# A change to a kernel

A Trainium2 kernel in Tile. Each change is traced through the code before it is run; then its result is given, and at the end why.

## The reference

~~~python
import jax, jax.numpy as jnp
from jax import lax
import numpy as np
D_MODEL = 4096
BATCH = 1
SEQ = 256
DEPTH = 1
N_BRANCHES = 2
POOL_WIDTH = D_MODEL // 2
CONV_WIDTH = D_MODEL // 2
POOL_WINDOWS = (2, 4, 8, 16)
N_POOL_GROUPS = len(POOL_WINDOWS)
POOL_GROUP_DIM = POOL_WIDTH // N_POOL_GROUPS
CONV_K = 3
NORM_EPS = 1e-6
SPLIT_SIZES = (POOL_WIDTH, POOL_WIDTH, CONV_WIDTH, CONV_WIDTH, CONV_WIDTH, CONV_WIDTH,
               N_BRANCHES * D_MODEL)
PROJ_WIDTH = sum(SPLIT_SIZES)
SPLIT_POINTS = tuple(int(v) for v in np.cumsum(SPLIT_SIZES)[:-1])
kernel_name = "hybrid_pool_shortconv_gated_merge"
def rmsnorm(x, w):
    xf = x.astype(jnp.float32)
    y = xf * lax.rsqrt(jnp.mean(xf * xf, axis=-1, keepdims=True) + NORM_EPS)
    return (y * w.astype(jnp.float32)).astype(x.dtype)
def causal_multiscale_pool(u, pool_w, pool_scale):
    b, s, _ = u.shape
    ug = u.reshape(b, s, N_POOL_GROUPS, POOL_GROUP_DIM).astype(jnp.float32)
    cs = lax.cumsum(ug, axis=1)
    cs_pad = jnp.concatenate([jnp.zeros((b, 1, N_POOL_GROUPS, POOL_GROUP_DIM), jnp.float32), cs], axis=1)
    t1 = jnp.arange(1, s + 1, dtype=jnp.float32)
    pooled = []
    for g, w in enumerate(POOL_WINDOWS):
        upper = cs_pad[:, 1:, g]
        lower = jnp.concatenate([jnp.zeros((b, w - 1, POOL_GROUP_DIM), jnp.float32),
                                 cs_pad[:, : s + 1 - w, g]], axis=1)
        count = jnp.minimum(t1, jnp.float32(w))[None, :, None]
        pooled.append((upper - lower) / count - ug[:, :, g])
    pooled = jnp.stack(pooled, axis=2).astype(u.dtype)
    mixed = jnp.einsum('bsgc,gcd->bsgd', pooled, pool_w)
    return mixed.reshape(b, s, POOL_WIDTH) * pool_scale
def causal_gated_shortconv(u, b_gate, c_gate, conv_w, conv_b):
    s = u.shape[1]
    v = c_gate * u
    vpad = jnp.pad(v, ((0, 0), (CONV_K - 1, 0), (0, 0)))
    y = conv_b + sum(conv_w[k] * vpad[:, k:k + s] for k in range(CONV_K))
    return b_gate * y
def setup_inputs(seed: int = 0) -> dict:
    key = jax.random.key(seed)
    ks = jax.random.split(key, 11)
    d = D_MODEL
    x = jax.random.normal(ks[0], (BATCH, SEQ, d), jnp.float32)
    norm_w = 1.0 + 0.02 * jax.random.normal(ks[1], (DEPTH, d), jnp.float32)
    w_in = jax.random.normal(ks[2], (DEPTH, d, PROJ_WIDTH), jnp.float32) * d ** -0.5
    pool_w = jax.random.normal(ks[3], (DEPTH, N_POOL_GROUPS, POOL_GROUP_DIM, POOL_GROUP_DIM), jnp.float32) * POOL_GROUP_DIM ** -0.5
    pool_scale = 1.0 + 0.1 * jax.random.normal(ks[4], (DEPTH, POOL_WIDTH), jnp.float32)
    conv_w = jax.random.normal(ks[5], (DEPTH, CONV_K, CONV_WIDTH), jnp.float32) * CONV_K ** -0.5
    conv_b = 0.02 * jax.random.normal(ks[6], (DEPTH, CONV_WIDTH), jnp.float32)
    gate_b = 0.02 * jax.random.normal(ks[7], (DEPTH, N_BRANCHES, d), jnp.float32)
    w_branch = jax.random.normal(ks[8], (DEPTH, N_BRANCHES, POOL_WIDTH, d), jnp.float32) * POOL_WIDTH ** -0.5
    w_out = jax.random.normal(ks[9], (DEPTH, d, d), jnp.float32) * d ** -0.5
    final_norm_w = 1.0 + 0.02 * jax.random.normal(ks[10], (d,), jnp.float32)
    return {"x": x, "norm_w": norm_w, "w_in": w_in, "pool_w": pool_w,
            "pool_scale": pool_scale, "conv_w": conv_w, "conv_b": conv_b,
            "gate_b": gate_b, "w_branch": w_branch, "w_out": w_out,
            "final_norm_w": final_norm_w}
def reference(x, norm_w, w_in, pool_w, pool_scale, conv_w, conv_b, gate_b, w_branch, w_out, final_norm_w):
    b, s, d = x.shape
    for l in range(DEPTH):
        h = rmsnorm(x, norm_w[l])
        proj = jnp.einsum('bsd,de->bse', h, w_in[l])
        u_p, z_p, u_c, b_c, c_c, z_c, g_logit = jnp.split(proj, SPLIT_POINTS, axis=-1)
        y_pool = causal_multiscale_pool(u_p, pool_w[l], pool_scale[l]) * jax.nn.silu(z_p)
        y_conv = causal_gated_shortconv(u_c, b_c, c_c, conv_w[l], conv_b[l]) * jax.nn.silu(z_c)
        ys = jnp.stack([y_pool, y_conv], axis=2)
        br = jnp.einsum('bsnc,ncd->bsnd', ys, w_branch[l])
        gates = jax.nn.sigmoid(g_logit.reshape(b, s, N_BRANCHES, d) + gate_b[l])
        merged = jnp.sum(gates * br, axis=2)
        x = x + jnp.einsum('bsd,de->bse', merged, w_out[l])
    return rmsnorm(x, final_norm_w)
_drawn_inputs = setup_inputs
def setup_inputs(seed=0):
    import zlib
    import numpy as np
    out = dict(_drawn_inputs(seed))
    spreads = {}
    factors = {'norm_w': 3.857, 'conv_b': 40.237, 'gate_b': 8.0, 'final_norm_w': 8.125, 'pool_scale': 8.0}
    for name, (base, spread) in spreads.items():
        noise = np.random.default_rng([zlib.crc32(name.encode()), seed]).standard_normal(out[name].shape)
        drawn = base * np.exp(spread * noise) if base else spread * noise
        out[name] = __import__('jax').numpy.asarray(drawn.astype(out[name].dtype))
    for name, factor in factors.items():
        out[name] = (out[name] * factor).astype(out[name].dtype)
    return out
~~~

## The kernel

This version passes the check below. Parts that the changes do not touch are left out, as marked.

~~~python
from collections import deque
from contextlib import ExitStack
import concourse.bass as bass
import concourse.tile as tile
from concourse import mybir
from concourse.masks import make_identity
from concourse._compat import with_exitstack
F32 = mybir.dt.float32
F32R = mybir.dt.float32r
BF16 = mybir.dt.bfloat16
AF = mybir.ActivationFunctionType
ALU = mybir.AluOpType
P = 128
T = 256
D = 4096
HALF = D // 2
NU = 1024
NH = 512
EPS = 1e-6
WINDOWS = (2, 4, 8, 16)
KB = 256
NP_X, NS_X = 9, 7
NB = 1
NP_Y, NS_Y = 6, 2
RING = 60
NRAW = 3
AHEAD = 3
TICK = 6
WARM, WARM_1, WARM_2 = 10, 6, 0
DIRECT_LAST = (0, 1)
PACE = 5
TAIL = 3
@with_exitstack
def hybrid_block(ctx: ExitStack, tc: tile.TileContext, x, x_t, norm_t, w_in, pool_w, pool_scale,
                 conv_t, gate_b, w_branch, w_out, final_norm_w, out):
    nc = tc.nc
    xf, of = x[0], out[0]
    win, wbr, wout, pw = w_in, w_branch, w_out, pool_w
    pin = tc.keep_in_program_order
    def act(dst, src, func=AF.Copy, **kw):
        return pin(nc.scalar.activation(dst, src, func, **kw))
    def tt(dst, a, b, op):
        return pin(nc.vector.tensor_tensor(out=dst, in0=a, in1=b, op=op))
    def mul(dst, a, b):
        return tt(dst, a, b, ALU.mult)
    def add(dst, a, b):
        return tt(dst, a, b, ALU.add)
    def sub(dst, a, b):
        return tt(dst, a, b, ALU.subtract)
    def stt(dst, a, s, b, op0, op1, **kw):
        return pin(nc.vector.scalar_tensor_tensor(out=dst, in0=a, scalar=s, in1=b, op0=op0, op1=op1, **kw))
    def load(dst, src):
        return pin(nc.sync.dma_start(dst, src))
    def move(dst, src):
        return pin(nc.gpsimd.dma_start(dst, src))
    const = ctx.enter_context(tc.tile_pool(name="const", bufs=1))
    PSUM = bass.MemoryType.PSUM
    psum = ctx.enter_context(tc.tile_pool(name="psum", bufs=1, space=PSUM))
    dram = ctx.enter_context(tc.tile_pool(name="dram", bufs=1, space=bass.MemoryType.DRAM))
    def sb(name, shape, dt=F32):
        return const.tile(shape, dt, name=name)
    arena = sb("arena", [P, (4 * NP_X + 7 * NS_X + 2 * NB) * KB], F32R)
    ring = sb("ring", [P, RING * KB], F32R)
    raw = sb("raw", [P, NRAW, 2 * NU])
    R = sb("R", [P, 2, NU])
    E = sb("E", [P, 2, NU])
    Y = sb("Y", [P, 2, NU])
    V = sb("V", [P, 2, NH])
# ... lines 69 to 72 left out
    par_n = sb("par_n", [P, 32])
    par = sb("par", [P, 64])
    rin = sb("rin", [P, 2])
    rout = sb("rout", [P, 2])
    ossq = sb("ossq", [P, 2, 6])
    PE0 = psum.tile([P, 2, NH], F32, name="sums0")
    PE1 = [psum.tile([P, NH], F32, name=f"sums1{n}") for n in range(2)]
    PF = [psum.tile([P, NH], F32, name=f"shared{i}") for i in range(4)]
    gates_d = dram.tile([2, 4, P, 2, NU], F32, name="gates_d")
    y_d = dram.tile([2, 2, P, 4, 2, T], F32, name="y_d")
    m_d = dram.tile([4, P, 4, 2, T], F32, name="m_d")
    z_d = dram.tile([2, P, 2, NU], F32, name="z_d")
    o_d = dram.tile([3, P, 2, NU], F32, name="o_d")
    xrows = xf.rearrange("(t p) d -> p t d", p=P)
    xhome = (R, E, Y, R)
    def xc(a, b=None):
        q = flat(xhome[a // 4])[:, a % 4 * 2 * T:((b or a + 1) - 1) % 4 * 2 * T + 2 * T]
        return q if b else q.rearrange("p (k c) -> p k c", k=2)
    def load_x(a, b, queue=None):
        pin((queue or nc.sync).dma_start(xc(a, b), x_t[:, a:b].rearrange("p q k c -> p (q k c)")))
    def flat(q):
        return q.rearrange("p o c -> p (o c)")
    place = {}
    def replace_by(name):
        if place:
            place["stack"].close()
        place["stack"] = stack = ExitStack()
        ctx.enter_context(stack)
        return stack.enter_context(tc.tile_pool(name=name, bufs=1))
    op = replace_by("opening")
    diag, ones, std = (op.tile([P, P], F32, name=n) for n in ("diag", "ones", "std"))
    rbc = op.tile([P, T], F32, name="rbc")
    warm = V[:, 0, 0:P].bitcast(BF16)
    def p_slot(i):
        return arena[:, 4 * KB * i:4 * KB * (i + 1)].rearrange("p (a k t c) -> p a k t c", a=2, k=2, t=2)
    def s_slot(i):
        n = 9 if i < NB else 7
        o = (4 * NP_X + 7 * i + 2 * min(i, NB)) * KB
        return arena[:, o:o + n * KB].rearrange("p (a o c) -> p a o c", a=2, o=n)
    def sp_slot(i):
        o = (4 * NP_X + 7 * i + 2 * min(i, NB)) * KB
        return arena[:, o:o + 4 * KB].rearrange("p (a k t c) -> p a k t c", a=2, k=2, t=2)
    Q3, Q5, Q6, Q7, A12, A22, A11, A21 = range(8)
    class Operand:
        def __init__(self, kind, view, region):
            self.kind, self.view, self.region = kind, view, region
            self.ready = False
    busy = {}
    class Ring:
        def __init__(self, size):
            self.size, self.head, self.live = size, 0, []
        def alloc(self, n):
            at = self.head if self.head + n <= self.size else 0
            for a, m, _, _ in self.live:
                if at < a + m and a < at + n:
                    return None
            if at == 0 and self.head + n > self.size and any(a >= self.head for a, *_ in self.live):
                return None
            block = [at, n, 0, n]
            self.live.append(block)
            self.head = at + n
            return block
        def release(self, block, n):
            block[2] += n
            while self.live and self.live[0][2]:
                first = self.live[0]
                first[0] += first[2]
                first[1] -= first[2]
                first[2] = 0
                if first[1]:
                    break
                self.live.pop(0)
    rg = Ring(RING)
    def piece(block, off, n):
        o = (block[0] + off) * KB
        return ring[:, o:o + n * KB]
    class Step:
        def __init__(self, unit, kind, src=None, op=None, **kw):
            self.unit, self.kind, self.src, self.op = unit, kind, src, op
            self.__dict__.update(kw)
            self.raw = None
            self.ending = False
            self.pre, self.post, self.first = [], [], []
        def micros(self):
# ... lines 157 to 180 left out
                def sums(_):
                    add(tv, q[:, 0:1].to_broadcast([P, 2, NH]), q[:, 1:3])
                def direct(block):
                    self.bd = block
                    d = piece(block, 0, 12).rearrange("p (i a n) -> p i a n", i=3, a=2)
                    self.dh, self.dl = d[:, :, 0], d[:, :, 1]
                    act(self.dh, q[:, 1:4])
                    add(q[:, 0], tv[:, 0], q[:, 2])
                    sub(self.dl, q[:, 1:4], self.dh.bitcast(F32))
                    add(q[:, 1], q[:, 0], q[:, 3])
                def t13(block):
                    self.b13 = block
                    t = piece(block, 0, 8).rearrange("p (i a n) -> p i a n", i=2, a=2)
                    self.h13, self.l13 = t[:, :, 0], t[:, :, 1]
                    act(self.h13, tv)
                    sub(self.l13, tv, self.h13.bitcast(F32))
                def t24(block):
                    self.b24 = block
                    t = piece(block, 0, 8).rearrange("p (i a n) -> p i a n", i=2, a=2)
                    self.h24, self.l24 = t[:, :, 0], t[:, :, 1]
                    act(self.h24, q[:, 0:2])
                    sub(self.l24, q[:, 0:2], self.h24.bitcast(F32))
                return self.pre + self.post + [(0, None, sums), (12, None, direct), (8, None, t13), (8, None, t24)]
            if self.kind == "B":
                def parts(block):
                    self.block = block
                    self.h = piece(block, 0, 8).rearrange("p (t n) -> p t n", t=2)
                    self.l = piece(block, 8, 8).rearrange("p (t n) -> p t n", t=2)
                    act(self.h, R)
                    sub(self.l, R, self.h.bitcast(F32))
                return [(16, lambda: self.unit.flags.get("base"), parts)]
            if self.kind == "M":
                g = self.g
                e = E.rearrange("p a n -> p (a n)")[:, g * 1024:(g + 1) * 1024].rearrange(
                    "p (k t) -> p k t", k=4)
                def weights(block):
                    self.bw = block
                    self.h = piece(block, 0, 8).rearrange("p (k n) -> p k n", k=4)
                    self.l = piece(block, 8, 8).rearrange("p (k n) -> p k n", k=4)
                    q = r.rearrange("p (k n) -> p k n", k=4)
                    act(self.h, q)
                    sub(self.l, q, self.h.bitcast(F32))
                def pooled(block):
                    self.ba = block
                    self.ah = piece(block, 0, 4).rearrange("p (k t) -> p k t", k=4)
                    self.al = piece(block, 4, 4).rearrange("p (k t) -> p k t", k=4)
                    act(self.ah, e)
                    sub(self.al, e, self.ah.bitcast(F32))
                return [(16, None, weights), (8, lambda: self.unit.flags.get(f"pooled{g}"), pooled)]
        def groups(self):
            gs = []
            if self in steps[0:2]:
                for n in range(2):
                    order = ((0, 0), (1, 0), (0, 1), (1, 1), (2, 0), (2, 1)) if self is steps[0] and n == 0 else (
                        [(i, k) for i in range(3) for k in range(2)])
                    for i, k in order:
                            for t in range(2):
                                ah, al = self.op.standing(k, t)
                                h, l = self.h[n][:, k], self.l[n][:, k]
                                gs.append([("E", t, n), [((ah, h), (al, h), (ah, l))[i]], None])
                    gs[-1][2] = [(self.blocks[n], 8)]
            elif self.kind == "P":
                order = [(t, n) for n in self.halves for t in self.toks]
                if self.ending:
                    order = [(t, n) for t in self.toks for n in self.halves]
                for t, n in order:
                    mm = []
                    for k in range(2):
                        ah, al = self.op.standing(k, t)
                        h, l = self.h[n][:, k], self.l[n][:, k]
                        mm += [(ah, h), (ah, l), (al, h)]
                    gs.append([("E", t, n), mm, None])
                    if self.final and t == self.toks[-1]:
                        gs[-1][2] = [(self.blocks[n], 8)]
            elif self.kind == "S":
                prods = {"M1": (A11, self.dh, self.dl, 0, ("F", 0, 0)),
                         "N3": (Q3, self.dh, self.dl, 1, ("E", 0, 0)),
                         "M2": (A12, self.dh, self.dl, 2, ("E", 0, 1)),
# ... lines 259 to 266 left out
                for nm in order:
# ... lines 268 to 272 left out
                    done = left[id(block)] == block[3]
                    gs.append([bank, mm, [(block, block[3] if self.closing else 4)] if done or not self.closing else None])
            return gs
    class Unit:
        def __init__(self, name, src, seq, ops, epi, scaled=False, before=None, dst=None):
            self.name, self.scaled, self.before, self.epi, self.dst = name, scaled, before, epi, dst or R
            self.flags = {}
            self.halves = False
            self.steps = []
            for kind, i in seq:
                if kind in "PS":
                    self.steps.append(Step(self, kind, src(i), ops[i],
                                           toks=(0, 1), halves=(0, 1), final=True, closing=False))
                elif kind == "B":
                    self.steps.append(Step(self, "B", band=i))
# ... lines 288 to 304 left out
        def closed(self, *banks):
            return all(self.seen.get(b, 0) == self.total.get(b, 0) for b in banks)
    SHARED = [("F", t, n) for t in range(2) for n in range(2)]
    def bank_of(b):
        kind, t, n = b
        return PF[2 * t + n] if kind == "F" else PE1[n] if t else PE0[:, n]
    def shared(i):
        return PF[i]
    def evacuate(u, t):
        dst = E if u.s else u.dst
        kw = dict(scale=rin[:, t:t + 1]) if u.scaled else {}
        if t == 0:
            act(dst[:, t], PE0.rearrange("p n c -> p (n c)"), **kw)
        else:
            for n in range(2):
                act(dst[:, t, n * NH:(n + 1) * NH], PE1[n], **kw)
    def joins(u):
        u.flags["joined"] = True
        def q(t, n):
            return u.dst[:, t, n * NH:(n + 1) * NH]
        def first():
            act(q(0, 1), shared(0))
            add(q(1, 0), q(0, 1), shared(3))
        return [first, lambda: add(q(1, 1), q(1, 0), shared(2)), lambda: sub(q(0, 0), shared(1), q(1, 0)),
                lambda: sub(q(1, 0), q(0, 0), shared(2))]
    def join(u):
        for f in joins(u):
            f()
    def halves(fn):
        return [lambda t=t: fn(t) for t in range(2)]
    def combine(u):
        d = u.dst
        if u.s:
            if not u.flags.get("joined"):
                join(u)
            if u.halves:
                queue.extend(halves(lambda t: add(d[:, t], d[:, t], E[:, t])))
            else:
                add(d, d, E)
        u.flags["base"] = True
    def transposes(src, done):
        items = []
        for j in range(4):
            def f(j=j):
                for i in range(2):
                    for t in range(2):
                        c = (2 * j + i) * P
                        pin(nc.tensor.transpose(shared(j)[:, i * T + t * P:i * T + (t + 1) * P],
                                                src[:, t, c:c + P], ident))
                done(j)
            items.append(f)
        return items
    def pairs(items):
        return [lambda a=a, b=b: (a(), b()) for a, b in zip(items[::2], items[1::2])]
    def put(dst, src):
        for k in range(2):
            move(dst[:, :, 1 - k], src.rearrange("p (q k) t -> p q k t", k=2)[:, :, k])
    def chan(tile_):
        return tile_.rearrange("p a n -> p (a n)").rearrange("p (b t) -> p b t", t=T)
    def bankview(j):
        return shared(j).rearrange("p (b t) -> p b t", t=T)
    def gap(n):
        return [None] * n
    def sigmoid_mul():
        return gap(4) + [lambda: act(E, R, AF.Sigmoid)] + gap(1) + [lambda: mul(R, R, E)]
    units = []
    def make_ops(np_, ns_, p_regions, s_regions):
        ops = []
        for i in range(np_):
            r = p_regions[i]
            v = p_slot(r[1]) if r[0] == "p" else sp_slot(r[1])
            ops.append(Operand("P", v, r))
        for i in range(ns_):
            ops.append(Operand("S", s_slot(s_regions[i][1]), s_regions[i]))
        return ops
    def standing_p(o):
        return lambda k, t: (o.view[:, 0, 1 - k, t], o.view[:, 1, 1 - k, t])
    def standing_s(o, places):
        return lambda k, t: (o.view[:, 0, places[k][t]], o.view[:, 1, places[k][t]])
# ... lines 384 to 387 left out
    y_ops = [make_ops(NP_Y, NS_Y, pl[n * NP_Y:(n + 1) * NP_Y], [("s", NB + n * NS_Y + i) for i in range(NS_Y)])
             for n in range(2)]
    m_ops = make_ops(NP_X, NS_X, [("p", i) for i in range(NP_X)], [("s", i) for i in range(NS_X)])
    def in_place(o):
        return Operand("P", sp_slot(o.region[1]), o.region)
    y_last = [y_ops[n][:NP_Y] + [in_place(o) for o in y_ops[n][NP_Y:]] for n in range(2)]
    all_ops = list(dict.fromkeys(x_ops + y_ops[0] + y_ops[1] + y_last[0] + y_last[1] + m_ops))
    for o in all_ops:
        o.standing = standing_p(o)
    def direct_at(i):
        return 7 if i < NP_X + NB else 0
# ... lines 399 to 403 left out
    def sequence(np_, ns_):
        ps, ss = list(range(np_)), list(range(np_, np_ + ns_))
        seq = [("P", ps.pop(0)) for _ in range(np_ - max(ns_ - 1, 0) if ns_ else np_)]
        while ss:
            seq.append(("S", ss.pop(0)))
            if ps:
                seq.append(("P", ps.pop(0)))
        return seq
    def spread_sequence(ns_, first=1, last=1):
        n = NP_X + NS_X
        ps, ss = list(range(n - ns_)), list(range(n - ns_, n))
        at = {first + (2 * i + 1) * (n - first - last) // (2 * ns_) for i in range(ns_)}
        return [("S", ss.pop(0)) if i in at else ("P", ps.pop(0)) for i in range(n)]
    few = NS_X - NB
    def late_sequence(ns_):
        n = NP_X + NS_X
        ps, ss = list(range(n - ns_)), list(range(n - ns_, n))
        seq = [("P", ps.pop(0)) for _ in range(n - 2 * ns_ + 1)]
        while ss:
            seq.append(("S", ss.pop(0)))
            if ps:
                seq.append(("P", ps.pop(0)))
        return seq
    seq_even = spread_sequence(NS_X)
    seq_late = late_sequence(few)
    seq_turned = spread_sequence(NS_X, 5)
    seq_0 = [("P", i) for i in range(NP_X + NS_X)]
    seq_y = sequence(NP_Y, NS_Y)
    seq_yp = [("P", i) for i in range(ny)]
    def in_unit(name, col, epi, seq=None, **kw):
        def src(i):
            return win[col // NU, i]
        units.append(Unit(name, src, seq or seq_late, x_ops, epi, scaled=True, **kw))
        return units[-1]
    def conv_units(c, first=False):
        base = 2 * HALF + c * NU
        def c_epi(u):
            items = gap(1) + [lambda: mul(R, R, Y)] + gap(8)
            def taps(j):
                v, y = bankview(j), chan(Y)
                for i in range(2):
                    b = 2 * j + i
                    kb = 8 * c + b
                    act(y[:, b], v[:, i], AF.Identity, scale=par[:, 32 + kb:33 + kb], bias=par[:, 48 + kb:49 + kb])
                for i in range(2):
                    b = 2 * j + i
                    kb = 8 * c + b
                    for s in (1, 2):
                        col = 16 * (2 - s) + kb
                        stt(y[:, b, s:], v[:, i, 0:T - s], par[:, col:col + 1], y[:, b, s:], ALU.mult, ALU.add)
            for f in transposes(R, taps):
                items += [f, None]
            return items
        def gate(j):
            y = chan(Y)[:, 2 * j:2 * j + 2]
            mul(y, bankview(j), y)
        def z_epi(u):
            return sigmoid_mul() + [lambda: move(z_d[c], R)]
        def b_epi(u):
            return [lambda: move(E, z_d[c])] + gap(6) + [lambda: mul(R, R, E)] + gap(4) + transposes(R, gate) + [
                lambda: put(y_d[1, c], chan(Y))]
        in_unit(f"cu{c}", base, lambda u: [], seq=seq_0 if first else seq_turned, dst=Y)
        in_unit(f"cc{c}", base + 2 * HALF, c_epi, seq=seq_even if c else None)
        in_unit(f"cz{c}", base + 3 * HALF, z_epi)
        in_unit(f"cb{c}", base + HALF, b_epi, seq=seq_even)
    def pool_units(c):
        def z_epi(u):
            return sigmoid_mul() + [
                lambda: move(E[:, 0], pool_scale[0, None, c * NU:(c + 1) * NU].to_broadcast([P, NU]))
            ] + gap(5) + [lambda: mul(Y, R, E[:, 0:1].to_broadcast([P, 2, NU]))]
        in_unit(f"pz{c}", HALF + c * NU, z_epi, seq=None if c else seq_turned)
        in_unit(f"pu{c}", c * NU, lambda u: [])
        return units[-1]
    def make_bands(c):
        if c == 0:
            pool = replace_by("bands")
            place.update(bands=pool.tile([P, 2, T], F32R, name="bands"), edge=pool.tile([P, 2, P], F32R, name="edge"))
            for t in range(16):
                pin(nc.gpsimd.memset(ic[:, t:t + 1], 1.0 / (t + 1)))
        bands, edge = place["bands"], place["edge"]
        for g in range(2):
            w = WINDOWS[2 * c + g]
            fb = flat(sa[:, 2 * g:2 * g + 2])
            pin(nc.gpsimd.memset(fb[:, 0:P], 1.0))
            pin(nc.gpsimd.affine_select(out=fb[:, 0:P], in_=fb[:, 0:P], pattern=[[-1, P]], base=0,
                                        channel_multiplier=1, compare_op=ALU.is_ge, fill=0.0))
            pin(nc.gpsimd.affine_select(out=fb[:, 0:P], in_=fb[:, 0:P], pattern=[[1, P]], base=w - 1,
                                        channel_multiplier=-1, compare_op=ALU.is_ge, fill=0.0))
            pin(nc.vector.tensor_reduce(out=cnt[:, g:g + 1], in_=fb[:, 0:P], axis=mybir.AxisListType.X, op=ALU.add))
            pin(nc.gpsimd.memset(fb, 1.0))
            pin(nc.gpsimd.affine_select(out=fb, in_=fb, pattern=[[1, T]], base=0, channel_multiplier=-1,
                                        compare_op=ALU.is_ge, fill=0.0))
            pin(nc.gpsimd.affine_select(out=fb, in_=fb, pattern=[[-1, T]], base=w - 1, channel_multiplier=1,
                                        compare_op=ALU.is_ge, fill=0.0))
            stt(edge[:, g], ident, -float(w), fb[:, 0:P], ALU.mult, ALU.add)
            pin(nc.vector.tensor_scalar(out=cnt[:, g:g + 1], in0=cnt[:, g:g + 1], scalar1=-1.0, scalar2=None,
                                        op0=ALU.mult))
            stt(bands[:, g, 0:P], ident, cnt[:, g:g + 1], fb[:, 0:P], ALU.mult, ALU.add)
            pin(nc.vector.tensor_copy(bands[:, g, P:T], fb[:, P:T]))
    def band_sums(st):
        c = st.band
        for b in range(8):
# ... lines 506 to 508 left out
            bands, edge = place["bands"], place["edge"]
            pin(nc.tensor.matmul(o, st.h[:, 0, cs], bands[:, g], start=True, stop=False))
            pin(nc.tensor.matmul(o, st.l[:, 0, cs], bands[:, g], start=False, stop=False))
            pin(nc.tensor.matmul(o[:, P:T], st.h[:, 1, cs], edge[:, g], start=False, stop=False))
            pin(nc.tensor.matmul(o[:, P:T], st.l[:, 1, cs], edge[:, g], start=False, stop=True))
        rg.release(st.block, 16)
        e = chan(E)
        for i in range(2):
            w = WINDOWS[2 * c + i]
            for j in (2 * i, 2 * i + 1):
                act(e[:, 2 * j:2 * j + 2], bankview(j), scale=1.0 / w)
                mul(e[:, 2 * j:2 * j + 2, 0:w - 1], bankview(j)[:, :, 0:w - 1],
                    ic[:, None, 0:w - 1].to_broadcast([P, 2, w - 1]))
            st.unit.flags[f"pooled{i}"] = True
    def mix(st):
        g = st.g
        for t in range(2):
            o = shared(2 * g + t)
            ts = slice(t * P, (t + 1) * P)
            for k in range(4):
                for i, (a, b) in enumerate(((st.ah, st.h), (st.ah, st.l), (st.al, st.h))):
                    pin(nc.tensor.matmul(o, a[:, k, ts], b[:, k], start=(k, i) == (0, 0), stop=(k, i) == (3, 2)))
        rg.release(st.bw, 16)
        rg.release(st.ba, 8)
        cs = slice(g * NH, (g + 1) * NH)
        for t in range(2):
            mul(R[:, t, cs], shared(2 * g + t), Y[:, t, cs])
        if g == 1:
            c = st.c
            def copy(j):
                act(chan(E)[:, 2 * j:2 * j + 2], bankview(j))
            queue.extend(gap(3) + transposes(R, copy) + [lambda: put(y_d[0, c], chan(E))])
    def gate_unit(n, c, before=None):
        def start():
            if before:
                before()
            move(Y[:, 0], gate_b[0, n, None, c * NU:(c + 1) * NU].to_broadcast([P, NU]))
        def epi(u):
            return gap(1) + halves(lambda t: add(R[:, t], R[:, t], Y[:, 0])) + gap(3) + [
                lambda: act(R, R, AF.Sigmoid), lambda: move(gates_d[n, c], R)]
        seq = {(0, 0): seq_late, (1, 3): spread_sequence(few)}.get((n, c), seq_even)
        u = in_unit(f"g{n}_{c}", 6 * HALF + n * D + c * NU, epi, seq=seq, before=start)
        u.halves = True
        return u
    def branch_unit(n, c):
        def epi(u):
            if n == 0:
                return gap(2) + [lambda: mul(Y, R, Y)]
            items = [lambda: move(E, gates_d[n, c])] + gap(7)
            def copy(j):
                act(chan(Y)[:, 2 * j:2 * j + 2], bankview(j))
            return items + [lambda: mul(R, R, E), None, lambda: add(R, R, Y)] + gap(5) + pairs(
                transposes(R, copy)) + [
                lambda: c < 3 and put(m_d[c], chan(Y)), lambda: merged.update({c: now[0] + (STORED if c < 3 else 0)})]
        def src(i):
            return wbr[n, c, i]
        direct = c == 3 and n in DIRECT_LAST
        units.append(Unit(f"b{n}_{c}", src, seq_yp if direct else seq_y, y_last[n] if direct else y_ops[n], epi,
                          before=None if n else lambda: move(Y, gates_d[n, c])))
        return units[-1]
    merged = {}
    def out_unit(c):
        cs = slice(c * NU, (c + 1) * NU)
        def start():
            move(Y[:, 0], final_norm_w[None, cs].to_broadcast([P, NU]))
        def epi(u):
            def square():
                for t in range(2):
                    act(E[:, t], R[:, t], AF.Square, accum_out=ossq[:, t, c:c + 1])
            return [lambda: move(E, xrows[:, :, cs])] + gap(10) + halves(lambda t: add(R[:, t], R[:, t], E[:, t])) + gap(3) + [
                square] + halves(lambda t: mul(R[:, t], R[:, t], Y[:, 0])) + [lambda: move(o_d[c], R)]
        def src(i):
            return wout[c, i]
        seq = seq_even if c else seq_late
        if c == 3:
            seq = spread_sequence(NS_X, 1, TAIL)
        units.append(Unit(f"o{c}", src, seq, m_ops, epi, before=start))
        units[-1].halves = True
        return units[-1]
    def fill_p(o, src):
        act(o.view[:, 0], src)
        sub(o.view[:, 1], src, o.view[:, 0].bitcast(F32))
        o.ready = True
    def sums_s(q, parts):
        a12, a22, a11, a21 = parts
        sub(q[:, Q5], a21, a22)
        sub(q[:, Q6], q[:, Q5], a11)
        sub(q[:, Q7], a11, a21)
        add(q[:, Q3], a12, q[:, Q6])
    def fill_s(o, parts, groups):
        sums_s(sa, parts)
# ... lines 600 to 609 left out
        o.ready = True
    def fill_direct(o, src):
        if o.kind == "P":
            for k in range(2):
                act(o.view[:, 0, 1 - k], src[:, k])
            for k in range(2):
                sub(o.view[:, 1, 1 - k], src[:, k], o.view[:, 0, 1 - k].bitcast(F32))
            o.ready = True
        else:
            fill_s(o, [src[:, 1, 0], src[:, 1, 1], src[:, 0, 0], src[:, 0, 1]], [(A12, src[:, 1]), (A11, src[:, 0])])
    stages = [sa[:, 4:8]]
    class Fill:
        def __init__(self, o, src, free, ready):
            self.o, self.free, self.ready, self.src = o, free, ready, src
            self.at = self.st = None
        def fetch(self, st):
            self.at, self.st = now[0], st
            move(flat(st), self.src)
        def fill(self):
            if self.o.kind == "P":
                fill_p(self.o, self.st.rearrange("p (k t) c -> p k t c", k=2))
            else:
                fill_s(self.o, [self.st[:, k] for k in range(4)], [(A12, self.st)])
    class Direct:
        def __init__(self, o, src, free, ready):
            self.o, self.free, self.ready, self.src = o, free, ready, src
            self.at, self.st = None, None
        def fill(self):
            fill_direct(self.o, self.src)
    fills = deque()
    now, filled, units_done = [0], [0], [False]
    LANDING, STORED = 6, 7
    def pop_fill(force=False):
# ... lines 643 to 653 left out
        if st is not None and to_come:
            nxt = next((f for f in to_come if f.free()), None if used else to_come[0])
            if nxt is not None:
                nxt.fetch(st)
    def later(o, src, free, ready):
        fills.append(Fill(o, src, free, ready))
    conv_units(0, first=True)
# ... lines 661 to 679 left out
        seq = psteps[0:3] + [b] + psteps[3:5] + ms + psteps[5:7]
# ... lines 681 to 698 left out
    last = units[-1]
    assert all(s.kind == "P" for s in last.steps[-TAIL:])
    tail = last.steps[-TAIL:]
    for u in units:
        u.steps[-1].ending = True
    def uses(o):
        return sum(1 for s in steps if s.op is o)
    for o in all_ops:
        o.left = uses(o)
    def freed(prev):
        return lambda: prev is None or prev.left == 0
    by_region = {o.region: o for o in x_ops}
    pin(nc.vector.memset(warm, 0.0))
    make_identity(nc, ident)
    pin(nc.gpsimd.memset(ones, 1.0))
    def warm_up(n):
        for _ in range(n):
            pin(nc.tensor.matmul(shared(3)[:, 0:2 * P], warm[:, 0:P], warm, start=True, stop=True))
    warm_up(WARM)
    pin(nc.scalar.dma_start(par_n, norm_t))
    pin(nc.vector.memset(rout, 0.0))
    act(rout, rout)
    sums_x = shared(2)[:, 0:2]
    def rstd():
        m, d = sb("mean", [P, 2]), sb("dev_x", [P, 2])
        pin(nc.vector.tensor_scalar(out=m, in0=sums_x, scalar1=1.0 / D, scalar2=EPS, op0=ALU.mult, op1=ALU.add))
        act(d, m, AF.Sqrt)
        pin(nc.vector.reciprocal(out=rin, in_=d))
        mul(m, m, rin)
        stt(m, m, -0.5, rin, ALU.mult, ALU.mult)
        stt(rin, m, 1.5, rin, ALU.add, ALU.mult)
    sq = sa.rearrange("p o c -> p (o c)")
    def square(c):
        src = xc(2 * c, 2 * c + 2)
        if c == 0:
            act(sq, src, AF.Square)
        else:
            act(flat(V), src, AF.Square)
            add(sq, sq, flat(V))
        if c == 7:
            add(sq[:, 0:2 * T], sq[:, 0:2 * T], sq[:, 2 * T:])
    def sum_squares():
        for t in range(2):
            for k in range(2):
                pin(nc.tensor.matmul(sums_x[:, t:t + 1], sq[:, k * T + t * P:k * T + (t + 1) * P], ones[:, 0:1],
                                     start=k == 0, stop=k == 1))
    def diagonals():
        for t, q in enumerate((diag, std)):
            pin(nc.vector.tensor_scalar(out=q, in0=ident, scalar1=rin[:, t:t + 1], scalar2=None, op0=ALU.mult))
    def spread():
        for t, q in enumerate((diag, std)):
            pin(nc.tensor.matmul(shared(2)[:, t * P:(t + 1) * P], ones, q, start=True, stop=True))
    def spread_out():
        pin(nc.vector.tensor_copy(rbc, shared(2)[:, 0:T]))
        pin(nc.vector.reciprocal(out=std, in_=rbc[:, 0:P]))
    def col(p, k):
        return par_n[:, 2 * p + k:2 * p + k + 1]
    def x_direct(p):
        o = x_ops[p]
        b = xc(p)
        for part in range(2):
            for k in range(2):
                q = b[:, k].rearrange("p (t c) -> p t c", t=2)
                if o.kind == "P":
# ... lines 763 to 770 left out
                else:
                    stt(l, q, col(p, k), h.bitcast(F32), ALU.mult, ALU.subtract)
        o.ready = True
    def x_sums(p):
        d = direct_at(p)
        h, l = (x_ops[p].view[:, part].bitcast(F32) for part in range(2))
        add(sa[:, A12:A12 + 2], h[:, A12:A12 + 2], l[:, A12:A12 + 2])
        add(sa[:, A11:A11 + 2], h[:, d:d + 2], l[:, d:d + 2])
        both = sa[:, A12:A12 + 4].rearrange("p (k t) c -> p k (t c)", k=2)
        mul(both, both, rbc[:, None].to_broadcast([P, 2, T]))
        sums_s(sa, [sa[:, i] for i in (A12, A22, A11, A21)])
        mul(sa[:, Q3], sa[:, Q3], std)
    def x_parts(p):
        o = x_ops[p]
        for a, b in ((0, 4), (A11, A21)):
            act(o.view[:, 0, a:b], sa[:, a:b])
        for a, b in ((0, 4), (A11, A21)):
            sub(o.view[:, 1, a:b], sa[:, a:b], o.view[:, 0, a:b].bitcast(F32))
    def before(i, fn, *args):
        steps[i].pre.append((0, None, lambda _: fn(*args)))
    def after(i, fn, *args):
        steps[i].post.append((0, None, lambda _: fn(*args)))
    def at(i, fn, *args):
        steps[i].first.append(lambda: fn(*args))
    squares = {2: 0, 3: 1, 4: 2, 5: 3, 6: 4, 7: 5, 8: 6, 9: 7}
    seconds = {14: 10, 15: 11, 16: 12, 17: 13, 19: 14, 21: 15, 28: 9}
    n0 = len(units[0].steps)
    for i in range(1, n0):
        before(i, x_direct, i)
    for i, c in squares.items():
        after(i, square, c)
    before(6, load_x, 12, 16)
    before(6, move, par, conv_t)
    at(10, sum_squares)
    at(10, rstd)
    at(10, diagonals)
    at(10 + 1, spread)
    at(10 + 1, spread_out)
    for i, p in seconds.items():
        before(i, x_sums, p)
        after(i, x_parts, p)
    before(33, make_bands, 0)
    loaded = [s for s in steps if s.src is not None]
    for i, s in enumerate(loaded):
        s.load_index = i
    state = dict(limit=0, nl=0, np=0, micros=None, prepared=0, now=0, mm=0)
    queue = deque()
    def issue_load(s):
        i = s.load_index
        r = raw[:, i % NRAW]
        if s.kind == "M":
            load(r.rearrange("p (k n) -> p k n", k=4), s.src)
        elif i == 0:
            q = r.rearrange("p (k n) -> p k n", k=2)
            load(q[:, 0, 0:NH], s.src[:, 0, 0:NH])
            load_x(0, 1)
            load(q[:, 1, 0:NH], s.src[:, 1, 0:NH])
            load(q[:, :, NH:NU], s.src[:, :, NH:NU])
        else:
            load(r.rearrange("p (k n) -> p k n", k=2), s.src)
        s.raw = r
    x_with = {0: (1, 2), 1: (2, 4), 3: (4, 6), 4: (6, 8), 5: (8, 10), 6: (10, 12)}
    def pump():
        while True:
            moved = False
            nl = state["nl"]
            if nl < len(loaded) and (nl < NRAW or loaded[nl - NRAW].prepared):
                issue_load(loaded[nl])
                state["nl"] += 1
                if nl in x_with:
                    load_x(*x_with[nl])
                moved = True
            i = state["np"]
            if i < len(steps) and i <= state["limit"]:
                s = steps[i]
                if s.src is None or s.raw is not None:
                    if state["micros"] is None:
                        state["micros"] = deque(s.micros())
                    if state["micros"]:
                        size, guard, fn = state["micros"][0]
                        if guard is None or guard():
                            block = rg.alloc(size) if size else True
                            if block is not None:
                                state["micros"].popleft()
                                fn(block)
                                moved = True
                    if not state["micros"]:
                        s.prepared = True
                        state["micros"] = None
                        state["np"] += 1
                        moved = True
            if not moved:
                return
    for s in steps:
        s.prepared = False
    def tick():
        if queue:
            f = queue.popleft()
            if f:
                f()
        pop_fill()
    def multiply(u, st, group):
        b, mm, release = group
        ps = bank_of(b)
        for lhs, rhs in mm:
            n = u.seen.get(b, 0)
            pin(nc.tensor.matmul(ps, lhs, rhs, start=n == 0, stop=n == u.total[b] - 1))
            u.seen[b] = n + 1
        for block, n in release or ():
            rg.release(block, n)
        state["mm"] += len(mm)
    def after_group(u, b):
        if b[0] == "E" and u is not last:
            t = b[1]
            if u.closed(("E", t, 0), ("E", t, 1)) and not u.flags.get(f"e{t}"):
                u.flags[f"e{t}"] = True
                evacuate(u, t)
        while state["mm"] >= TICK:
            state["mm"] -= TICK
            tick()
        state["limit"] = state["now"] + min(AHEAD, state["now"] + 1)
        pump()
    pump()
    warm_up(WARM_1)
    def order_of(seq):
        return [i for _, i in seq]
    def queue_fills():
        owner = dict(by_region)
        def place_of(o):
            prev, owner[o.region] = owner[o.region], o
            return freed(prev)
        def from_y(n, o, i):
            later(o, y_d[n, i // 4][:, i % 4].rearrange("p k t -> p (k t)"), place_of(o), lambda: n == 0 or units_done[0])
        def from_m(o, i):
            c = i // 4
            if c < 3:
                later(o, m_d[c][:, i % 4].rearrange("p k t -> p (k t)"), place_of(o),
                      lambda: c in merged and now[0] >= merged[c])
            else:
                src = chan(Y)[:, 2 * (i % 4):2 * (i % 4) + 2].rearrange("p k (t c) -> p k t c", t=2)
                fills.append(Direct(o, src, place_of(o), lambda: 3 in merged))
        for n in range(2):
            for i in order_of(seq_y):
                from_y(n, y_ops[n][i], i)
        for n in DIRECT_LAST:
            for i in range(NP_Y, ny):
                from_y(n, y_last[n][i], i)
        for i in order_of(seq_late):
            from_m(m_ops[i], i)
    def run_step(u, st):
        if st.kind == "B":
            band_sums(st)
            state["mm"] += 10
            after_group(u, ("F", 0, 0))
            return
        if st.kind == "M":
            mix(st)
            state["mm"] += 24
            after_group(u, ("F", 0, 0))
            return
        for f in st.first:
            f()
        while not st.op.ready:
            pop_fill(True)
        gs = st.groups()
        for i, g in enumerate(gs):
            multiply(u, st, g)
            if i == len(gs) - 1:
                st.op.left -= 1
            if st is not steps[0] or i >= len(gs) // 2 - 1:
                after_group(u, g[0])
            if st is steps[0] and i == len(gs) // 2 - 1:
                warm_up(WARM_2)
    for u in units:
        if u is units[units.index(last_x) + 1]:
            units_done[0] = True
        if u.name == "pu1":
            make_bands(1)
        if u is last_x:
            stages.append(replace_by("more").tile([P, 4, P], F32, name="sb"))
# ... lines 951 to 953 left out
        for st in u.steps:
# ... lines 955 to 960 left out
            pump()
            if u.before and st is u.steps[len(u.steps) * 3 // 4]:
                assert not queue, u.name
                u.before()
# ... lines 965 to 973 left out
    def unpark(c):
        i = last_raw + c
        parked[c] = raw[:, i % NRAW].rearrange("p (t n) -> p t n", t=2)
        load(parked[c], o_d[c])
# ... lines 978 to 1004 left out
    pre, pre_h, var_h, dev = (sb(name, [P, 2]) for name in ("pre", "pre_h", "var_h", "dev"))
    def ts(dst, a, s1, s2, op0, op1=ALU.bypass):
        pin(nc.vector.tensor_scalar(out=dst, in0=a, scalar1=s1, scalar2=s2, op0=op0, op1=op1))
    def finish_half(t, n):
        w = NH // (1 + n)
        for i in range(1 + n):
            cs = slice(n * NH + i * w, n * NH + (i + 1) * w)
            add(R[:, t, cs], bank_of(("E", t, n))[:, i * w:(i + 1) * w], R[:, t, cs])
            act(V[:, n, i * w:(i + 1) * w], R[:, t, cs], AF.Square, accum_out=ossq[:, t, 3 + n + i:4 + n + i])
        if n == 0:
            mul(E[:, t, 0:NH], R[:, t, 0:NH], Y[:, 0, 0:NH])
    def finish(t):
        q, h, r, s, v = (a[:, t:t + 1] for a in (pre, pre_h, rout, dev, var_h))
        part = ossq[:, t, 5:6]
        pin(nc.vector.tensor_reduce(out=q, in_=ossq[:, t:t + 1, 0:5], axis=mybir.AxisListType.X, op=ALU.add))
        ts(h, q, -0.5 / D, -0.5 * EPS, ALU.mult, ALU.add)
        ts(q, q, 1.0 / D, EPS, ALU.mult, ALU.add)
        act(s, part, AF.Sqrt, scale=1.0 / D, bias=q)
        ts(v, part, -0.5 / D, h, ALU.mult, ALU.add)
        pin(nc.vector.reciprocal(out=r, in_=s))
        ts(v, v, r, r, ALU.mult, ALU.mult)
        ts(r, v, 1.5, r, ALU.add, ALU.mult)
        for c, queue_ in ((0, nc.sync), (1, nc.scalar), (2, nc.sync), (3, nc.sync)):
            if c == 1:
                act(parked[c][:, t], parked[c][:, t], scale=r)
            elif c == 0:
                for n in range(2):
                    v = parked[c][:, t, n * NH:(n + 1) * NH]
                    pin(nc.vector.tensor_scalar(out=v, in0=v, scalar1=r, scalar2=None, op0=ALU.mult))
                    pin(queue_.dma_start(of[t * P:(t + 1) * P, n * NH:(n + 1) * NH], v))
                continue
            elif c == 2:
                pin(nc.vector.tensor_scalar(out=parked[c][:, t], in0=parked[c][:, t], scalar1=r, scalar2=None, op0=ALU.mult))
            else:
                pin(nc.vector.tensor_scalar(out=E[:, t, 0:NH], in0=E[:, t, 0:NH], scalar1=r, scalar2=None, op0=ALU.mult))
                stt(E[:, t, NH:NU], R[:, t, NH:NU], r, Y[:, 0, NH:NU], ALU.mult, ALU.mult)
            pin(queue_.dma_start(of[t * P:(t + 1) * P, c * NU:(c + 1) * NU], E[:, t] if c == 3 else parked[c][:, t]))
    for t in range(2):
        for ns in ((0, 1),) if t == 0 else ((0,), (1,)):
            for st in tail:
                st.toks, st.halves, st.final = (t,), ns, (t, ns[-1]) == (1, 1)
                while not st.op.ready:
                    pop_fill(True)
                for g in st.groups():
                    multiply(last, st, g)
            for n in ns:
                finish_half(t, n)
        finish(t)
_OUTS = [((1, 256, 4096), "float32")]
def _layout(i):
    import numpy as _np
    def by_step(w, pairs, units):
        return w.reshape(pairs, 2, P, units, NU).transpose(3, 0, 2, 1, 4)
    return {
        "x": i["x"],
        "x_t": i["x"][0].T.reshape(D // T, 2, P, T).transpose(2, 0, 1, 3),
        "norm_t": i["norm_w"][0].reshape(-1, P).T,
        "w_in": by_step(i["w_in"][0], D // T, -1),
        "pool_w": i["pool_w"][0].reshape(4, 4, P, NH).transpose(0, 2, 1, 3),
        "pool_scale": i["pool_scale"],
        "conv_t": _np.concatenate([i["conv_w"][0].reshape(-1, P), i["conv_b"][0].reshape(-1, P)]).T,
        "gate_b": i["gate_b"],
        "w_branch": _np.stack([by_step(w, HALF // T, -1) for w in i["w_branch"][0]]),
        "w_out": by_step(i["w_out"][0], D // T, -1),
        "final_norm_w": i["final_norm_w"],
    }
def kernel(**inputs):
    import numpy as _np
    import concourse.bacc as _bacc
    import concourse.tile as _tile
    from concourse import mybir as _mybir
    from concourse.bass_utils import run_bass_kernel_spmd as _run
    nc = _bacc.Bacc("TRN2", target_bir_lowering=False, num_devices=1)
    arrays, args = {}, []
    for name, a in _layout({n: _np.asarray(a) for n, a in inputs.items()}).items():
        a = _np.ascontiguousarray(a)
        arrays[f"in_{name}_dram"] = a
        args.append(nc.dram_tensor(f"in_{name}_dram", a.shape, _mybir.dt.from_np(a.dtype), kind="ExternalInput").ap())
    for i, (shape, dtype) in enumerate(_OUTS):
        dt = _mybir.dt.from_np(_np.dtype(dtype))
        args.append(nc.dram_tensor(f"out_{i}_dram", shape, dt, kind="ExternalOutput").ap())
    with _tile.TileContext(nc) as tc:
        hybrid_block(tc, *args)
    r = _run(nc, [arrays], core_ids=[0])
    return r.results[0]["out_0_dram"]
~~~

## The check

Each version is built for the chip and then run in the instruction-level simulator with its race detector on. The run must end, and the outputs must be finite and agree with the reference within bounds. A version can fail by a data race, a semaphore race, a deadlock, NaN or inf, wrong values, a read of memory that it has not written, or a refusal by the build. The simulator fills memory that was never written with NaN and refuses most reads of bytes that still belong to an earlier tile. Tile gives a tile its slot at its first write; tiles of one tag take their slots in the order in which the code first writes them, while other ready work may be reordered; a deadlock over slots is found when the kernel is built. The race detector takes semaphore waits and drains, with what follows from them, as order. Queue order serves between TensorE's matmuls and transposes, except in the row-tile case below; on another engine it does not order a compute instruction's write after an earlier compute instruction's read, whatever the distance. It also counts as data races, when nothing orders them, two engines on one PSUM bank and 32-partition quadrant, reads included; two matmuls from different row tiles of one tiling mode into one bank and quadrant; and two Pool instructions in which different Q7 cores both read or both write the same 16 partitions, the cores being counted from each operand's start partition. A wait on an engine's compute instruction covers its earlier compute instructions. Most reads of SBUF or PSUM bytes last written under another tensor's name are refused, padding included.

## Change 1, to the kernel above

~~~diff
--- before.py
+++ after.py
@@ -31,7 +31,7 @@
 PACE = 5
 TAIL = 3
 @with_exitstack
-def hybrid_block(ctx: ExitStack, tc: tile.TileContext, x, x_t, norm_t, w_in, pool_w, pool_scale,
+def hybrid_block(ctx: ExitStack, tc: tile.TileContext, x, x_t, norm_t, w_first, w_in, pool_w, pool_scale,
                  conv_t, gate_b, w_branch, w_out, final_norm_w, out):
     nc = tc.nc
     xf, of = x[0], out[0]
@@ -234,10 +234,10 @@
                     order = ((0, 0), (1, 0), (0, 1), (1, 1), (2, 0), (2, 1)) if self is steps[0] and n == 0 else (
                         [(i, k) for i in range(3) for k in range(2)])
                     for i, k in order:
-                            for t in range(2):
-                                ah, al = self.op.standing(k, t)
-                                h, l = self.h[n][:, k], self.l[n][:, k]
-                                gs.append([("E", t, n), [((ah, h), (al, h), (ah, l))[i]], None])
+                        for t in range(2):
+                            ah, al = self.op.standing(k, t)
+                            h, l = self.h[n][:, k], self.l[n][:, k]
+                            gs.append([("E", t, n), [((ah, h), (al, h), (ah, l))[i]], None])
                     gs[-1][2] = [(self.blocks[n], 8)]
             elif self.kind == "P":
                 order = [(t, n) for n in self.halves for t in self.toks]
@@ -462,7 +462,7 @@
         def b_epi(u):
             return [lambda: move(E, z_d[c])] + gap(6) + [lambda: mul(R, R, E)] + gap(4) + transposes(R, gate) + [
                 lambda: put(y_d[1, c], chan(Y))]
-        in_unit(f"cu{c}", base, lambda u: [], seq=seq_0 if first else seq_turned, dst=Y)
+        in_unit(f"cu{c}", base, lambda u: [], seq=seq_0 if first else spread_sequence(NS_X, 4), dst=Y)
         in_unit(f"cc{c}", base + 2 * HALF, c_epi, seq=seq_even if c else None)
         in_unit(f"cz{c}", base + 3 * HALF, z_epi)
         in_unit(f"cb{c}", base + HALF, b_epi, seq=seq_even)
@@ -554,10 +554,10 @@
         def epi(u):
             if n == 0:
                 return gap(2) + [lambda: mul(Y, R, Y)]
-            items = [lambda: move(E, gates_d[n, c])] + gap(7)
+            items = [lambda: move(E, gates_d[n, c])] + gap(8)
             def copy(j):
                 act(chan(Y)[:, 2 * j:2 * j + 2], bankview(j))
-            return items + [lambda: mul(R, R, E), None, lambda: add(R, R, Y)] + gap(5) + pairs(
+            return items + [lambda: mul(R, R, E), lambda: add(R, R, Y)] + gap(5) + pairs(
                 transposes(R, copy)) + [
                 lambda: c < 3 and put(m_d[c], chan(Y)), lambda: merged.update({c: now[0] + (STORED if c < 3 else 0)})]
         def src(i):
@@ -736,12 +736,11 @@
             act(flat(V), src, AF.Square)
             add(sq, sq, flat(V))
         if c == 7:
-            add(sq[:, 0:2 * T], sq[:, 0:2 * T], sq[:, 2 * T:])
+            for n in (2 * T, T):
+                add(sq[:, 0:n], sq[:, 0:n], sq[:, n:2 * n])
     def sum_squares():
         for t in range(2):
-            for k in range(2):
-                pin(nc.tensor.matmul(sums_x[:, t:t + 1], sq[:, k * T + t * P:k * T + (t + 1) * P], ones[:, 0:1],
-                                     start=k == 0, stop=k == 1))
+            pin(nc.tensor.matmul(sums_x[:, t:t + 1], sq[:, t * P:(t + 1) * P], ones[:, 0:1], start=True, stop=True))
     def diagonals():
         for t, q in enumerate((diag, std)):
             pin(nc.vector.tensor_scalar(out=q, in0=ident, scalar1=rin[:, t:t + 1], scalar2=None, op0=ALU.mult))
@@ -800,7 +799,7 @@
     for i, c in squares.items():
         after(i, square, c)
     before(6, load_x, 12, 16)
-    before(6, move, par, conv_t)
+    before(6, load, par, conv_t)
     at(10, sum_squares)
     at(10, rstd)
     at(10, diagonals)
@@ -822,10 +821,10 @@
             load(r.rearrange("p (k n) -> p k n", k=4), s.src)
         elif i == 0:
             q = r.rearrange("p (k n) -> p k n", k=2)
-            load(q[:, 0, 0:NH], s.src[:, 0, 0:NH])
+            load(q[:, 0, 0:NH], w_first[0, 0])
             load_x(0, 1)
-            load(q[:, 1, 0:NH], s.src[:, 1, 0:NH])
-            load(q[:, :, NH:NU], s.src[:, :, NH:NU])
+            load(q[:, 1, 0:NH], w_first[0, 1])
+            load(q[:, :, NH:NU], w_first[1].rearrange("k p n -> p k n"))
         else:
             load(r.rearrange("p (k n) -> p k n", k=2), s.src)
         s.raw = r
@@ -899,8 +898,9 @@
         def place_of(o):
             prev, owner[o.region] = owner[o.region], o
             return freed(prev)
-        def from_y(n, o, i):
-            later(o, y_d[n, i // 4][:, i % 4].rearrange("p k t -> p (k t)"), place_of(o), lambda: n == 0 or units_done[0])
+        def from_y(n, o, i, ready=None):
+            later(o, y_d[n, i // 4][:, i % 4].rearrange("p k t -> p (k t)"), place_of(o),
+                  ready or (lambda: n == 0 or units_done[0]))
         def from_m(o, i):
             c = i // 4
             if c < 3:
@@ -914,7 +914,7 @@
                 from_y(n, y_ops[n][i], i)
         for n in DIRECT_LAST:
             for i in range(NP_Y, ny):
-                from_y(n, y_last[n][i], i)
+                from_y(n, y_last[n][i], i, lambda: all(o.ready for q in y_ops for o in q))
         for i in order_of(seq_late):
             from_m(m_ops[i], i)
     def run_step(u, st):
@@ -1059,6 +1059,7 @@
         "x": i["x"],
         "x_t": i["x"][0].T.reshape(D // T, 2, P, T).transpose(2, 0, 1, 3),
         "norm_t": i["norm_w"][0].reshape(-1, P).T,
+        "w_first": i["w_in"][0][:T, 2 * HALF:2 * HALF + NU].reshape(2, P, 2, NH).transpose(2, 0, 1, 3),
         "w_in": by_step(i["w_in"][0], D // T, -1),
         "pool_w": i["pool_w"][0].reshape(4, 4, P, NH).transpose(0, 2, 1, 3),
         "pool_scale": i["pool_scale"],
~~~

### Trace

1. The diff, hunk by hunk.
 - The signature gains `w_first` between `norm_t` and `w_in`.
 - In `groups`, the `for t` body of the first-step branch is re-indented.
 - `cu1` takes `spread_sequence(NS_X, 4)` in place of `seq_turned`. This touches PF, PE0, PE1, Y and E.
 - In the `branch_unit` epilogue, `gap(7)` becomes `gap(8)` and the `None` between `mul` and `add` goes. This touches E, R, Y and PF.
 - `square` at c == 7 folds `sq` twice, and `sum_squares` issues one matmul per `t` into `sums_x` (PF[2]).
 - `par` is loaded on the sync queue instead of Pool.
 - The first raw load reads `w_first`.
 - `from_y` takes an optional `ready`, and the `y_last` fills use it.
 - `_layout` gains `w_first`.

2. Argument order. Could every later argument shift by one? `kernel` appends arguments in the dict order of `_layout`: x, x_t, norm_t, w_first, w_in, and so on. The signature reads `x, x_t, norm_t, w_first, w_in, pool_w`. Positions agree, and `out` is still appended last.

3. Contents of `w_first`. The slice `[:T, 2 * HALF:2 * HALF + NU]` has rows 0..255 and columns 4096..5119. `reshape(2, P, 2, NH)` gives (k, p, n, c), and `transpose(2, 0, 1, 3)` gives (n, k, p, c).
 The old source was `win[col // NU, 0]` with col = 4096, which is unit 4, pair 0, laid out [p, k, 1024] from the same rows and columns.
 `w_first[0, 0]` is [128, 512] with n=0, k=0, and it goes to `q[:, 0, 0:NH]`. `w_first[0, 1]` goes to `q[:, 1, 0:NH]`. `w_first[1].rearrange("k p n -> p k n")` is [128, 2, 512] and goes to `q[:, :, NH:NU]`.
 All four quarters of `raw[:, 0]` receive the values they held before. Partitions come from dim 0 on the SBUF side, and the last dim is contiguous. The dtype stays float32, so no cast is asked of the sync queue. Each partition run is 2 KiB, so descriptor counts stay far below any limit.

4. Re-indentation in `groups`. The three statements stay inside `for t`, and `gs[-1][2]` keeps its column under `for n`. No behaviour moves.

5. `cu1` sequence. With n=16, ns=7, first=4, last=1, the term is (2i+1)*11//14: 0, 2, 3, 5, 7, 8, 10. `at` is {4, 6, 7, 9, 11, 12, 14}: seven distinct places, so `ss` is emptied by seven pops and `ps` by nine. Index 15 is a P step, so the unit still ends on P.
 Operands 0..8 remain P and 9..15 remain S, as `x_ops` was built.

6. Can the earlier start of S trample the previous epilogue's transposes in PF? If the predecessor is `cb0`, as `conv_units` orders units within a block, its queue is move, 6 gaps, mul, 4 gaps, four transposes, put. The transposes are items 13 to 16 and the put is item 17.
 A P step has 2*2 groups of 6 matmuls, which is 24, and `TICK` is 6, so it gives 4 ticks. Four P steps give 16 ticks, where the old five gave 20. The fourth transpose therefore lands on tick 16, just before the first S group.
 If one combine item stands ahead in the queue, the last transpose is item 17 and falls after the first one or two S groups. It writes shared(3), which is ("F", 1, 1). The printed S products begin M1 to ("F", 0, 0), N3 to an E bank, M2 to an E bank. The loop order and the queue insertion lines are left out.
 A transpose into a bank with no open accumulation does no harm: the later group's first matmul has `start=n == 0`, and Tile orders it after `gate(3)` reads the bank. The margin is thin but holds on the printed lines.

7. Y in the same place. `gate` and `put(y_d[1, c], chan(Y))` use Y until about tick 17 or 18. `cu1` has `dst=Y`, but an S unit evacuates to E (`dst = E if u.s else u.dst`), and Y is first written in `joins`, after its shared banks have closed at step 14. The put is issued long before, and Tile orders the write after the DMA's read.

8. Branch epilogue. The old length before `pairs` was 1+7+1+1+1+5 = 16. The new one is 1+8+1+1+5 = 16. Transposes keep their ticks. `mul(R, R, E)` moves one tick later and is followed directly by `add(R, R, Y)`, a same-engine read after write. The Trainium skill's VectorE page says the drain alone does not make that safe, but R is a tile and Tile emits the semaphore. The next unit's evacuation into E comes at its end, well after item 10.

9. Sum of squares. `sq` is [128, 1024], laid out (q, k, token). With n=512, columns 0..511 gain 512..1023. With n=256, columns 0..255 gain 256..511. Each add writes exactly its first input, and the second input is disjoint.
 Column t*128+c then holds the sum over q and k, where the old matmul pair summed k. `sq[:, t * P:(t + 1) * P]` against `ones[:, 0:1]` gives token sums.
 Does the second `start=True` in the same bank erase column 0? The Trainium skill's PSUM page says it clears bits, not data, and nothing later accumulates on column 0. Values stand. The only change is rounding order in fp32.

10. `par`. `conv_t` is [128, 64] float32, matching `par`. It is still issued in the `pre` of step 6, before any `taps`. It has no earlier reader to wait for, so it cannot stall the sync queue in a cycle, and Tile gives `taps` its wait on the new queue.

11. `from_y`. The new guard is `all(o.ready for q in y_ops for o in q)`. The comprehension's `o` is local to it, so `place_of(o)` still sees the parameter. Can it stay false for ever? The operands it names do not include the in-place `y_last` ones, and every one of them is used by `b0_0` or `b1_0`. `run_step` fills each with `while not st.op.ready`.
 The `y_last` fills are needed only at c == 3, and their region frees only after the c < 3 uses of the S operands. No cycle follows.
 For n = 1 the guard also implies the old `units_done[0]`, since `y_ops[1]` fills need it. The selection inside `pop_fill` is partly left out. Delaying early `y_last` candidates keeps their staging from being claimed before the `y_ops` are filled.

12. Weighing. No new tile is allocated, and each new read has its writer: `w_first` is an input, and `sq` is written by the earlier squares. The riskiest access is the last transpose of the epilogue beside `cu1`'s first S step, closed by 16 ticks in four P steps and by shared(3) not being among the first banks printed. Unit order and the epilogue insertion lines are unseen. The forecast is that the version passes.

Verdict before the run: it passes the check (chance of passing: 85 in 100).

### Result

The version passed the check. It also gave the right result on a Trainium2 chip.

## Why change 1 passed

A near version gave wrong values:

~~~text
output 0 (1, 256, 4096): relative error 2.263e-01 (under 2e-2 is asked for); farthest at (0, 79, 3634): -8.647482872009277 for 6.650346755981445
~~~

From that version to this one:

~~~diff
--- before.py
+++ after.py
@@ -1060,5 +1060,5 @@
         "x_t": i["x"][0].T.reshape(D // T, 2, P, T).transpose(2, 0, 1, 3),
         "norm_t": i["norm_w"][0].reshape(-1, P).T,
-        "w_first": i["w_in"][0][:T, :NU].reshape(2, P, 2, NH).transpose(2, 0, 1, 3),
+        "w_first": i["w_in"][0][:T, 2 * HALF:2 * HALF + NU].reshape(2, P, 2, NH).transpose(2, 0, 1, 3),
         "w_in": by_step(i["w_in"][0], D // T, -1),
         "pool_w": i["pool_w"][0].reshape(4, 4, P, NH).transpose(0, 2, 1, 3),
~~~

The easiest place to break is the host-built `w_first`. `issue_load` for i == 0 no longer reads `s.src`, which was `win[col // NU, i]`, so nothing in the kernel ties the array's columns to the first unit.

That unit is `cu0`, built by `in_unit(f"cu{c}", base, ...)` with `base = 2 * HALF + c * NU`, which is 4096 for c = 0. The line `[:T, 2 * HALF:2 * HALF + NU]` takes rows 0 to 255 and columns 4096 to 5119, exactly pair 0 of unit 4. `transpose(2, 0, 1, 3)` gives (half, k, p, n), which the three loads index in that order.

The near version sliced `[:T, :NU]`, columns 0 to 1023, which belong to u_p. Shapes, bytes and synchronisation were the same, so nothing was refused and nothing raced. One of the sixteen pairs of `cu0`'s contraction used wrong weights, so u_c was wrong in its first 1024 channels. Through `cc0`, `cb0`, the conv branch's units `b1_0` to `b1_3` and `w_out` this reaches every output column: finite values with a relative error of 2.263e-01.

The deciding rule comes from the code: the prepacked columns must equal the unit's `col`.

The trace in hindsight. The forecast was right. Step 3 decided it: columns 4096 to 5119, unit 4, and all four quarters of `raw[:, 0]` matched. Step 12 ranked the transpose beside `cu1` as the riskiest access, while the near version broke at the slice that step 3 had closed. Step 6 rested on an unseen unit order and queue insertion, and step 11 on a partly unseen `pop_fill`. The pass settles that the shifted `cu1` sequence, the second fold of `sq` and the new fill guard hold in the simulator's run, and the right chip result agrees.

To carry over. When a load is redirected from an indexed weight tensor to a host-packed copy, recompute the copy's row and column range from the consuming unit's offset; matching shapes prove nothing about which columns were packed.
